# A change to a kernel

A Trainium2 kernel in raw Bass. Each change is traced through the code before it is run; then its result is given, and at the end why.

## The inputs

From the reference program:

~~~python
D_MODEL = 1024
BATCH = 1
SEQ = 512
DEPTH = 1
EPS = 1e-6
NEG_INF = -1e30
FORCE_SCORE = 1e4
N_BRANCH = 3
GMLP_WIDTH = 1024
GMLP_GROUPS = 4
GMLP_GROUP_DIM = GMLP_WIDTH // GMLP_GROUPS
GMLP_CHUNK = 128
NSA_HEADS = 16
NSA_KV_GROUPS = 4
NSA_HEAD_DIM = 64
NSA_HPG = NSA_HEADS // NSA_KV_GROUPS
NSA_Q_WIDTH = NSA_HEADS * NSA_HEAD_DIM
NSA_KV_WIDTH = NSA_KV_GROUPS * NSA_HEAD_DIM
CMP_BLOCK = 32
CMP_STRIDE = 16
CMP_HIDDEN = 256
SEL_BLOCK = 64
SEL_TOP_N = 16
WINDOW = 512
NSA_Q_CHUNK = 64
RNN_WIDTH = 1024
RNN_HEADS = 16
RNN_HEAD_DIM = RNN_WIDTH // RNN_HEADS
CONV_WIDTH = 4
LRU_C = 8.0
D_FF = -(-8 * D_MODEL // (3 * 256)) * 256
IN_SPLITS = (GMLP_WIDTH, GMLP_WIDTH, NSA_Q_WIDTH, 6 * NSA_KV_WIDTH, N_BRANCH * NSA_HEADS, RNN_WIDTH, RNN_WIDTH, N_BRANCH * D_MODEL)
D_IN = sum(IN_SPLITS)
DEPTH_2 = 2
HEAD_DIM = 64
N_HEADS_A = 8
N_HEADS_B = 8
N_KV_HEADS_B = 2
DILATED_BRANCHES = ((128, 1), (512, 4), (2048, 16))
WINDOW_B = 128
REL_BUCKETS = 32
RWKV_HEAD = 64
def setup_inputs(seed=0):
    out = dict(first_inputs(seed))
    for name, value in second_inputs(seed + 1).items():
        if name != "x":
            out[name + "_2"] = value
    return out
def setup_inputs(seed=0):
    import zlib
    import numpy as np
    out = dict(_drawn_inputs(seed))
    spreads = {}
    factors = {'gmlp_ln_b': 2.707,
     'nsa_pe_k': 8.0,
     'rnn_ba': 4.947,
     'rnn_bx': 3.595,
     'attn_sink_2': 8.0,
     'rk_gn_w_2': 2.744,
     'rk_gn_b_2': 6.57,
     'rk_w1_2': 6.127,
     'rk_w2_2': 5.954}
    for name, (base, spread) in spreads.items():
        noise = np.random.default_rng([zlib.crc32(name.encode()), seed]).standard_normal(out[name].shape)
        drawn = base * np.exp(spread * noise) if base else spread * noise
        out[name] = __import__('jax').numpy.asarray(drawn.astype(out[name].dtype))
    for name, factor in factors.items():
        out[name] = (out[name] * factor).astype(out[name].dtype)
    return out
~~~

## The kernel

This version passes the check below. Parts that the changes do not touch are left out, as marked.

~~~python
import math
import numpy as np
import concourse.bass as bass
from concourse import mybir
F32 = mybir.dt.float32
F32R = mybir.dt.float32r
BF16 = mybir.dt.bfloat16
ALU = mybir.AluOpType
ACT = mybir.ActivationFunctionType
AX = mybir.AxisListType
P = 128
S = 512
D = 1024
NB = D // P
QT = S // P
PIECE = 2048
UNIT = 1024
RING = 3
# ... lines 19 to 24 left out
MLP = 4096
# ... lines 26 to 29 left out
CH = 64
NCH = S // CH
# ... lines 32 to 53 left out
PIECES, PIECE0, SPLIT, SPLIT0 = [], {}, [], {}
for _name, _total in STREAM:
    PIECE0[_name] = len(PIECES)
    if _name not in RAW:
        SPLIT0[_name] = len(SPLIT)
# ... lines 59 to 62 left out
GROUP_OF = {n: i for i, names in enumerate(GROUPS) for n in names}
GROUP_END = [max(s for s, (n, _, _) in enumerate(SPLIT) if n in names) + 1 for names in GROUPS]
# ... lines 65 to 78 left out
    def at(self, *event):
        if self.counting:
            return self.values.get(event)
        return self.values[event]
class Lane:
    def __init__(self, name, e, signals):
        self.name, self.e, self.signals, self.met, self.newest = name, e, signals, {}, None
    def wait_ge(self, mark):
        if mark is None or self.signals.counting:
            return
        sem, value = mark
        if self.met.get(sem.name, 0) < value:
            self.met[sem.name] = value
            self.e.wait_ge(sem, value)
    def up(self, name, *events, by=1):
        s = self.signals
        s.counts[name] = s.counts.get(name, 0) + by
        self.newest = (s.semaphore(name), s.counts[name])
        for event in events:
            s.values[event] = self.newest
        return self.newest[0], by
    def mark(self, *event):
        self.signals.values[event] = self.newest
# ... lines 102 to 109 left out
def memory(nc, I, out):
    g = Core()
    g.I, g.out, g.sig = I, out, Signals(nc)
    g.at = g.sig.at
    base = -(-nc.sbuf_base // 64) * 64
    g.psum = [nc.alloc_psum_tensor(f"bank{i}", [P, 512], F32) for i in range(4)]
    g.psum_pair = nc.alloc_psum_tensor("banks4_5", [P, 1024], F32)[:, :]
    g.psum += [g.psum_pair[:, 0:512], g.psum_pair[:, 512:1024]]
    g.psum += [nc.alloc_psum_tensor(f"bank{i}", [P, 512], F32) for i in range(6, 8)]
    g.bank_of, g.bank_last, g.turn, g.rotating = {}, {}, 0, ROT
    def area(name, at, n, dtype=F32):
        assert at + n <= (nc.sbuf_usable_end - base) // 4, (name, at, n)
        return nc.alloc_sbuf_tensor_at(name, [P, n], dtype, offset=base + 4 * at)[:, :]
    def pair(name, at, n):
        return [area(f"{name}_hi", at, n, F32R), area(f"{name}_lo", at + n, n, F32R)]
    def three(ap, b):
        return ap.rearrange("p (a b) -> p a b", b=b)
    def by_tokens(ap):
        return three(ap.rearrange("p a b -> p (a b)"), D)
    def outcome(name, weights, kt, next_norm, next_weights, out, gains, parts, junk=None, turned=None):
        t = Core()
        t.name, t.weights, t.last, t.kt, t.nx, t.next = name, weights, weights[-1], kt, next_norm, next_weights
        t.out, t.gain, t.next_gain, t.parts, t.turned = out, gains[:, 0:D], gains[:, D:2 * D], parts, turned
        t.junk = junk
        return t
    class Shelf:
        def __init__(self, name, at, size):
            self.ap, self.top, self.size = area(name, at, size), 0, size
        def take(self, n):
            a = self.ap[:, self.top:self.top + n]
            self.top += n
            assert self.top <= self.size, (self.top, self.size)
            return a
        def take3(self, a, b):
            return three(self.take(a * b), b)
# ... lines 145 to 148 left out
    W0 = SLOT0 + 6 * UNIT
# ... lines 150 to 154 left out
    g.vec, at = {}, 0
    for name, n in VECS:
        g.vec[name] = g.vec_t[:, at:at + n]
        at += n
    g.ident, g.tri, g.bd, g.bdm = (k.take(P) for _ in range(4))
    g.eps = k.take(4)
# ... lines 161 to 178 left out
    L.pre.nx, L.pre.out, L.pre.next_gain, L.pre.parts, L.pre.turned = "pre_mix", by_tokens(L.yB), L.yC[:, 0:2, :].rearrange(
        "p a b -> p (a b)"), L.hs, None
    L.sqs = L.yA[:, 0:2, :].rearrange("p a b -> p (a b)")
    a = Shelf("nsa", W1, END - W1)
    L.qT = a.take3(NB, S)
    L.ks, L.kw = (a.take3(4, S) for _ in range(2))
# ... lines 185 to 204 left out
    late = [a.take(S) for _ in range(2)]
# ... lines 206 to 221 left out
    high = [area(f"y_hi{j}", at, NB * S, F32R) for j, at in enumerate((W1 + 2 * NB * S, W1))]
    low = [area(f"y_lo{j}", at, NB * S, F32R) for j, at in enumerate([W0 + c * NB * S for c in (2, 3, 4)] + [W1 + NB * S])]
    L.ys = [[high[c % 2], low[c]] for c in range(4)]
# ... lines 225 to 239 left out
    A.qT, A.kT, A.kb = a.take3(NB, S), a.take3(4, S), a.take3(2, S)
# ... lines 241 to 246 left out
    late = [a.take3(QT, S) for _ in range(4)]
# ... lines 248 to 265 left out
        at = W0 + layer * 2 * NB * S
# ... lines 267 to 271 left out
    R = Core()
    g.R = R
    a = Shelf("rwkv", W0, 3 * NB * S + 4 * S)
    R.kv = a.take(2 * NB * S).rearrange("p (a b s) -> p a b s", a=2, s=S)
    R.rT = a.take3(NB, S)
    R.kT, R.vT = R.kv[:, 0], R.kv[:, 1]
    R.hT = R.vT
    R.lw, R.la = a.take(S), a.take(S)
    R.tg = a.take3(2, S)
    W3 = W0 + a.size
    R.mixes = [pair(f"mix{j}", W3 + 2 * j * NB * S, NB * S) for j in range(2)]
    a = Shelf("rwkv_in", W3 + 4 * NB * S, 48 + 3 * S)
    R.own = a.take(48)
    R.raw = [a.take(S) for _ in range(3)]
    R.small = pair("mix_small", W3 + 4 * NB * S + a.size, 3 * S)
    R.kept = three(x_area, S)
    R.AR = [g.slots[(PIECE0["w_ro"] + (j + 1) % 3) % RING].rearrange("p (d c a t) -> p d c a t", d=2, a=2, t=CH) for j in range(3)]
    R.BR = [x_area[:, 2048 * j:2048 * (j + 1)].rearrange("p (a u t) -> p a u t", a=2, t=CH) for j in range(2)]
    a = Shelf("scan_a", SLOT0, 3 * UNIT)
    R.LK = a.take(2048).rearrange("p (a u t) -> p a u t", a=2, t=CH)
    R.X = a.take3(2 * NCH, CH)
    lows = [area(f"scan_low{j}", SLOT0 + 3 * UNIT + (SPLIT0["w_ro"] + j) % 3 * UNIT, UNIT) for j in range(3)]
    R.Y, R.XT = three(lows[0], CH), [three(q, CH) for q in lows[1:]]
    a = Shelf("scan_head", W3 + 2 * NB * S, 2 * NB * S)
    R.eye, R.centre = a.take(CH), a.take(CH)
    R.rm = a.take(S)
    R.wd = [a.take3(2, P) for _ in range(2)]
    R.halves = a.take(48)
    R.w0h, R.a0h, R.ka2, R.omka = R.halves[:, 0:16], R.halves[:, 16:32], R.halves[:, 32:40], R.halves[:, 40:48]
    R.kkh = a.take(8)
    R.kk = a.take(S)
    R.sg, R.ta, R.kd = (a.take3(2, S) for _ in range(3))
    R.e1 = a.take(1056)
    ed = [R.e1[:, 522 * d:522 * d + 522] for d in range(2)]
    R.e0 = three(R.e1[:, 0:1044], 522)[:, :, 1:521].rearrange("p d (c t) -> p d c t", t=65)[:, :, :, 0:CH]
    R.e1s = [three(ed[0][:, 2:522], 65)[:, :, 0:CH], three(ed[1][:, 0:520], 65)[:, :, 0:CH]]
    R.wcs = [a.take3(2, NCH) for _ in range(3)]
    R.BB, R.KB = (a.take3(2, S) for _ in range(2))
    a = Shelf("scan_b", W3, 2 * NB * S)
    R.LM = [a.take3(2 * NCH, CH) for _ in range(2)]
    R.G1, R.TBK = [a.take3(2 * NCH, CH) for _ in range(2)], [a.take3(4 * NCH, CH) for _ in range(2)]
    R.TB, R.TK = [q[:, 0:2 * NCH] for q in R.TBK], [q[:, 2 * NCH:4 * NCH] for q in R.TBK]
    a = Shelf("scan_c", W3 + 4 * NB * S, END - W3 - 4 * NB * S)
    R.wg = [a.take3(2, P) for _ in range(2)]
    R.lm = a.take(2 * 6 * CH).rearrange("p (d l a) -> p d l a", d=2, l=6)
    R.mM = a.take(4 * CH).rearrange("p (d a t) -> p d a t", d=2, a=2)
    assert 48 <= a.top - 16 * CH and a.top <= 48 + 3 * S
    R.TV = [a.take3(NCH, CH) for _ in range(2)]
# ... lines 320 to 327 stand in the diff
    M = g.M[0]
    M.t = outcome("mlp0_out", ("w_m200", "w_m201"), HMLP, "rwkv", "w_rr", M.out, M.gains, None, M.relu, R.hT)
    R.t = outcome("rwkv_out", ("w_ro",), NB, "mlp1", "w_m110", rwkv_out, rwkv_gains, g.M[1].hs)
# ... lines 331 to 333 left out
def cols(parts, k):
    return [p[:, k * S:(k + 1) * S] for p in parts]
def bank(g, pe, key, i=None):
    if i is None:
        i = g.turn % g.rotating
        g.turn += 1
    if i in g.bank_last:
        pe.wait_ge(g.at("drained", g.bank_last[i]))
    g.bank_last[i] = key
    g.bank_of[key] = i
    return g.psum[i]
def filled(g, lane, key):
    lane.wait_ge(g.at("filled", key))
    return g.psum[g.bank_of[key]]
def fence(g, lane, phase):
    for other in ("pe", "act", "dve", "pool"):
        lane.wait_ge(g.at("end", phase, other))
def end(g, lane, phase):
    g.sig.values[("end", phase, lane.name)] = lane.newest
def raw_unit(g, s):
# ... lines 354 to 359 stand in the diff
    piece, raw = raw_unit(g, s)
    act.wait_ge(g.at("landed", piece))
    if s >= 3:
        act.wait_ge(g.at("unit_read", s - 3))
    act.e.activation(halves(g, s)[0], raw, ACT.Copy).then_inc(*act.up("act_unit_high", ("high", s)))
def low_unit(g, lane, s):
    piece, raw = raw_unit(g, s)
    hi, lo = halves(g, s)
    lane.wait_ge(g.at("high", s))
    lane.e.tensor_tensor(lo, raw, hi.bitcast(F32), ALU.subtract).then_inc(*lane.up(f"{lane.name}_unit_low", ("low", s)))
def first_units(name):
    s = SPLIT0[name]
    return range(s, min(s + 3, GROUP_END[GROUP_OF[name]]))
def gemm_steps(name, kt, blocks):
    last = GROUP_END[GROUP_OF[name]]
    for nb in blocks:
        late = []
        for n in range(nb * kt, (nb + 1) * kt):
            if n % 8 == 7 and SPLIT0[name] + n // 8 + 3 < last:
                if n < (nb + 1) * kt - 1:
                    yield "unit", SPLIT0[name] + n // 8 + 3
                else:
                    late = [("unit", SPLIT0[name] + n // 8 + 3)]
        yield "block", nb
        yield from late
def token_steps(name, sets):
    last = GROUP_END[GROUP_OF[name]]
# ... lines 387 to 394 left out
def pe_gemm(g, pe, name, kt, blocks, part, ready, reads=False, after=None):
    for nb in blocks:
        key = (name, nb)
        ps = bank(g, pe, key)
# ... lines 399 to 420 left out
def pe_token_gemm(g, pe, name, sets, part, ready):
    for n in range(sets):
        banks = [bank(g, pe, (name, (n, qt))) for qt in range(QT)]
        for k in range(NB):
            s = SPLIT0[name] + (n * NB + k) // 2
            hi, lo = (q[:, (k % 2) * 512:(k % 2) * 512 + 512] for q in halves(g, s))
            pe.wait_ge(g.at("high", s))
            pe.wait_ge(g.at("low", s))
            for qt, ps in enumerate(banks):
                for event in ready(k, qt):
                    pe.wait_ge(g.at(*event))
                xh, xl = (p[:, qt * P:(qt + 1) * P] for p in part(k))
# ... lines 433 to 444 left out
def out_steps(name, kt, last):
    for f in range(2 * kt):
        s = SPLIT0[name] + f // 2 + 3
        if f % 2 and s < GROUP_END[GROUP_OF[name]]:
            yield "unit", s
        if f == kt - 1 or (f == 2 * kt - 1 and not last):
            for q in range(QT):
# ... lines 452 to 458 stand in the diff
        for k, q in [(k, q) for k in range(kt - late) for q in range(QT)] + [(k, q) for q in range(QT) for k in range(kt - late, kt)]:
            if late and t.nx and q == QT - 1 and k in (kt - late + 2, kt - 1):
                pe_turn(g, pe, t, int(k == kt - 1))
            f = n * kt + k
            s = SPLIT0[name] + f // 2
            hi, lo = (w[:, half_of(f % 2)] for w in halves(g, s))
            xh, xl = (x[:, q * P:(q + 1) * P] for x in part(k))
# ... lines 466 to 471 left out
            pe.e.matmul(ps[:, :], xh, lo, start=False, stop=False, skip_group_check=True)
            m = pe.e.matmul(ps[:, :], xl, hi, start=False, stop=k == kt - 1, skip_group_check=True)
            if k == kt - 1:
                m.then_inc(*pe.up("pe_block", ("filled", (name, (n, q)))))
            elif f % 2 and q == QT - 1:
# ... lines 477 to 484 stand in the diff
def pe_turn(g, pe, t, q):
    for c in range(2):
        ps = bank(g, pe, ("turned", t.nx, q, c))
        pe.wait_ge(g.at("normed", t.nx, q))
        for j in range(4):
            m = pe.e.transpose(ps[:, j * P:(j + 1) * P], t.out[:, q, (4 * c + j) * P:(4 * c + j + 1) * P], g.ident)
        m.then_inc(*pe.up("pe_turned", ("filled", ("turned", t.nx, q, c))))
# ... lines 492 to 499 left out
    act.e.activation(dst, src, ACT.Square, accum_out=g.st[:, q, n:n + 1]).then_inc(*act.up("act_norm", ("squared", t.name, n, q)))
# ... lines 501 to 519 left out
        high_part(g, act, (t.nx, q, c), turned_block(g, act, t, q, c), [turned_part(t, p, q, c) for p in t.parts])
def dve_turned(g, dve, t, q):
    if t.turned is not None:
        drain_copy(g, dve, ("turned", t.nx, q, 1), t.turned[:, 4:8, q * P:(q + 1) * P], turned_block(g, dve, t, q, 1), ("stream", q, 1))
        return
    for c in range(2):
        low_part(g, dve, (t.nx, q, c), turned_block(g, dve, t, q, c), [turned_part(t, p, q, c) for p in t.parts])
# ... lines 527 to 534 stand in the diff
            act_out_square(g, act, t, *i)
    units = list(first_units(t.next)) if t.next else []
    for q in range(QT):
        act_out_square(g, act, t, 1, q)
        act_out_root(g, act, t, q)
        if not t.nx:
            continue
        if q >= 2:
            act_turned(g, act, t, q - 2)
            act_unit(g, act, units[q - 2])
        act.wait_ge(g.at("stream_new", t.name, q))
        act_pre_root(g, act, t, q)
    if t.nx:
        act_turned(g, act, t, 2)
        act_turned(g, act, t, 3)
        act_unit(g, act, units[2])
def dve_out_sum(g, dve, t, n, q):
    out = t.out[:, q, half_of(n)]
    ps = filled(g, dve, (t.last, (n, q)))
# ... lines 554 to 567 left out
def dve_stream(g, dve, t, q):
# ... lines 569 to 574 left out
    dve.e.scalar_tensor_tensor(x, t.out[:, q, :], g.st[:, q, 4:5], x, ALU.mult, ALU.add).then_inc(
        *dve.up("dve_stream", ("stream_new", t.name, q)))
def dve_normed(g, dve, t, q):
    dve.wait_ge(g.at("root", t.nx, q))
    dve.e.reciprocal(g.st[:, q, 7:8], g.st[:, q, 6:7]).then_inc(*dve.up("dve_norm"))
# ... lines 580 to 587 stand in the diff
            dve_out_sum(g, dve, t, *i)
        else:
# ... lines 590 to 592 left out
    units = list(first_units(t.next)) if t.next else []
# ... lines 594 to 609 left out
def pool_gains(g, pool, t):
    for dst, name in ((t.gain, t.name), (t.next_gain, t.nx)):
        if name:
            pool.e.dma_start(dst, g.I["gains"][GAINS[name], :].partition_broadcast(P)).then_inc(
                *pool.up("gains_landed", ("gains", t.name), by=16))
# ... lines 615 to 621 left out
    for what, i in out_steps(t.weights[0], t.kt, False):
# ... lines 623 to 627 left out
def high_part(g, act, key, src, part):
    act.e.activation(part[0], src, ACT.Copy).then_inc(*act.up("act_part_high", ("part_high", key)))
def low_part(g, lane, key, src, part):
    lane.wait_ge(g.at("part_high", key))
    lane.e.tensor_tensor(part[1], src, part[0].bitcast(F32), ALU.subtract).then_inc(
        *lane.up(f"{lane.name}_part_low", ("part_low", key)))
def split_events(key):
    return ("part_high", key), ("part_low", key)
def drain_copy(g, lane, key, dst, src, *events, last=True):
    events = events + ((("drained", key),) if last else ())
    if lane.name == "act":
        return lane.e.activation(dst, src, ACT.Copy).then_inc(*lane.up("act_drained", *events))
    return lane.e.tensor_copy(dst, src).then_inc(*lane.up("dve_drained", *events))
# ... lines 641 to 654 left out
        ps = bank(g, pe, ("mixed", fb))
# ... lines 656 to 665 left out
    units = first_units("w_v")
# ... lines 667 to 677 left out
    for what, i in token_steps("w_v", 2):
# ... lines 679 to 681 left out
        half, qt = i
# ... lines 683 to 685 left out
    for what, i in gemm_steps("w_u", NB, range(NB)):
# ... lines 687 to 703 left out
    units = first_units("w_v")
# ... lines 705 to 715 left out
    for what, i in token_steps("w_v", 2):
        if what == "unit":
            low_unit(g, dve, i)
    for half in range(2):
# ... lines 720 to 730 left out
    for what, i in gemm_steps("w_u", NB, range(NB)):
# ... lines 732 to 746 left out
        ps = filled(g, dve, ("mixed", fb))
# ... lines 748 to 754 left out
    L, I = g.L1, g.I
# ... lines 756 to 774 left out
    ps = bank(g, pe, "gates")
    for event in split_events("gate_w"):
        pe.wait_ge(g.at(*event))
    for k in range(NB):
        xh, xl = cols(L.hs, k)
# ... lines 780 to 785 left out
    ps = bank(g, pe, "gates_t")
# ... lines 787 to 792 left out
    what, half = nb // 2, nb % 2
# ... lines 794 to 807 left out
    for what, i in gemm_steps("w_q", NB, range(NB)):
# ... lines 809 to 817 left out
    for what, i in gemm_steps("w_kv", NB, range(8)):
# ... lines 819 to 823 left out
    ps = filled(g, act, "gates_t")
# ... lines 825 to 2047 left out
def pe_heads(pe, out, left, right, start=True, stop=True, cross=0):
    for h in range(2):
        rows, to = slice(64 * h, 64 * h + 64), slice(64 * (h ^ cross), 64 * (h ^ cross) + 64)
        m = pe.e.matmul(out[to], left[rows], right[rows], start=start, stop=stop, skip_group_check=True)
    return m
# ... lines 2053 to 2056 left out
def pe_quarter(pe, out, left, right, frm, to, start=True, stop=True):
    rows, into = slice(64 * frm, 64 * frm + 64), slice(64 * to, 64 * to + 64)
    return pe.e.matmul(out[into], left[rows], right[rows], start=start, stop=stop, skip_group_check=True)
def block(ps, n):
    return ps[:, n * CH:(n + 1) * CH]
# ... lines 2062 to 2084 left out
ORDER = {"pe": "mmmaatmahramarmamratmmamhammahamrtammamamaamamatamaahmmaamaram",
         "act": "tthtttrrmrrmthrthmmhhtmmhhtmmhmmmrmmmahhhmmhhmmmmmmm",
         "dve": "ammmmmammamhaatamamaahmmattarrttammhahaharhaammahahahahmmatmhahhaa",
# ... lines 2088 to 2094 stand in the diff
                next(running[k], None)
        for rest in running.values():
            for _ in rest:
                pass
# ... lines 2099 to 2394 left out
def pool_middle(g, pool, b):
    R, o = g.R, b % 2
    def masked(level, d):
# ... lines 2398 to 2421 left out
def pe_advance(g, pe, b):
    R, o = g.R, b % 2
    AR, BR, XT, G1, TB, TK, TV = R.AR[b % 3], R.BR[o], R.XT[o], R.G1[o], R.TB[o], R.TK[o], R.TV[o]
    before, answer, change = ([g.psum[4 + k][:, j * CH:(j + 1) * CH] for k in range(2)] for j in range(3))
    O = [g.psum[6 + d] for d in range(2)]
    for i in range(NCH):
# ... lines 2428 to 2440 stand in the diff
        if i:
            pe.wait_ge(g.at("u", b, i))
        else:
            for j in range(2):
                pe.wait_ge(g.at("g1", b, j))
                pe.wait_ge(g.at("xt", b, 5, j))
                pe.wait_ge(g.at("tv", b, j))
            for d in range(2):
                pe.wait_ge(g.at("tbk", b, d, 0))
# ... lines 2450 to 2471 stand in the diff
    steps = g.psum_pair.rearrange("p (k x) -> p k x", k=2)
    before, answer, change = (steps[:, :, j * CH:(j + 1) * CH] for j in range(3))
    dve.wait_ge(g.at("wc", b))
    for i in range(NCH):
# ... lines 2476 to 2487 left out
        if i < NCH - 1:
# ... lines 2489 to 2491 left out
            for d in range(2):
                c = (i, NCH - 1 - i)[d]
                new = change[:, 1 - c % 2, :]
                if i:
                    dve.e.scalar_tensor_tensor(R.Sb[:, d, :], new, wc[:, d, c:c + 1], R.Sw[:, d, :], ALU.mult, ALU.add).then_inc(
                        *dve.up("dve_advance", ("state", b, i)))
                else:
# ... lines 2499 to 2508 stand in the diff
    pe.wait_ge(g.at("wg", b))
    pe.e.matmul(ps[:, :], g.R.wg[b % 2][:, d, :], g.R.tg[:, d, :], start=True, stop=True, skip_group_check=True).then_inc(
        *pe.up("pe_tail", ("filled", ("o_gate", b, d))))
# ... lines 2512 to 2519 left out
def y_part(g, b):
    return ("w_ro", b), g.R.rT[:, b, :], cols(g.R.ys, b)
def act_tail(g, act, b):
    R = g.R
    act.wait_ge(g.at("advanced", b))
    if b:
        act.wait_ge(g.at("o_sum", b - 1))
        high_part(g, act, *y_part(g, b - 1))
    for d in range(2):
# ... lines 2529 to 2534 stand in the diff
        elif b:
            act.wait_ge(g.at("o_scaled", b - 1, 1))
        act.e.activation(R.sq, R.oS[:, d, :], ACT.Square).then_inc(*act.up("act_tail", ("o_square", b, d)))
        yield
        act.e.activation(R.sq, filled(g, act, ("variance", b, d))[:, :], ACT.Ln, bias=g.eps[:, 1:2]).then_inc(
            *act.up("act_tail", ("drained", ("variance", b, d))))
        yield
        act.wait_ge(act.newest)
        act.e.activation(R.sq, R.sq, ACT.Exp, scale=-0.5).then_inc(*act.up("act_tail", ("o_root", b, d)))
        yield
def dve_tail(g, dve, b):
    R = g.R
    for d in range(2):
# ... lines 2548 to 2553 stand in the diff
    yield
    dve.wait_ge(g.at("o_bonus", b))
    for d in range(2):
        ps = filled(g, dve, ("o_gate", b, d))
        dve.e.scalar_tensor_tensor(R.oS[:, d, :], R.oS[:, d, :], g.vec["gn_b"][:, b:b + 1], ps[:, :], ALU.add, ALU.mult).then_inc(
            *dve.up("dve_tail", ("o_gated", b), ("drained", ("o_gate", b, d))))
        yield
def pool_tail(g, pool, b):
# ... lines 2562 to 2566 left out
    pool.e.tensor_tensor(R.rT[:, b, :], R.oS[:, 0, :], R.oS[:, 1, :], ALU.add).then_inc(*pool.up("pool_tail", ("o_sum", b)))
    yield
def first_head(head, first):
    return lambda b: head(b) if b else first
def pe_scan(g, pe, first):
    fence(g, pe, "rwkv_in")
# ... lines 2573 to 2585 stand in the diff
    dve.e.tensor_scalar(R.w0h, g.vec["w0"], 0.5, None, ALU.mult).then_inc(*dve.up("dve_head"))
    dve.e.tensor_scalar(R.a0h, g.vec["a0"], 0.5, None, ALU.mult).then_inc(*dve.up("dve_head"))
    dve.e.tensor_scalar(R.ka2, g.vec["k_a"], 0.5, None, ALU.mult).then_inc(*dve.up("dve_head"))
    dve.e.tensor_scalar(R.omka, g.vec["k_a"], -0.5, 1.0, ALU.mult, ALU.add).then_inc(*dve.up("dve_head"))
    dve.e.tensor_scalar(R.kkh, g.vec["k_k"], 0.5, None, ALU.mult).then_inc(*dve.up("dve_head", ("scan_set",)))
def dve_scan(g, dve, first):
    fence(g, dve, "rwkv_in")
    dve.wait_ge(g.at("scan_consts"))
# ... lines 2594 to 2662 stand in the diff
    pe.wait_ge(g.at("ident"))
    pe_front(g, pe)
# ... lines 2665 to 2674 left out
    first = pe_head(g, pe, 0)
# ... lines 2676 to 2679 left out
def act_program(g, act):
# ... lines 2681 to 2691 left out
    first = act_head(g, act, 0)
# ... lines 2693 to 2696 left out
def dve_program(g, dve):
# ... lines 2698 to 2708 left out
    first = dve_head(g, dve, 0)
# ... lines 2710 to 2713 left out
def pool_program(g, pool):
# ... lines 2715 to 2725 left out
    first = pool_head(g, pool, 0)
# ... lines 2727 to 2730 left out
def sp_scan(g, sp):
    R = g.R
    src = g.I["rk2"].rearrange("p (a n) -> p a n", a=4)
    def load(b, name, dst, a):
        sp.e.dma_start(dst[b % 2], src[:, a:a + 2, b * P:(b + 1) * P]).then_inc(*sp.up(f"{name}_landed{b % 2}", (name, b), by=16))
    sp.wait_ge(g.at("filled", ("w_rk", NB - 1)))
    for b in range(2):
        load(b, "wd", R.wd, 0)
    fence(g, sp, "rwkv_in")
    for b in range(2):
        load(b, "wg", R.wg, 2)
    for b in range(2, NB):
        sp.wait_ge(g.at("wd_read", b - 2))
        load(b, "wd", R.wd, 0)
# ... lines 2745 to 2760 stand in the diff
                    sp.wait_ge(g.at("high", s))
# ... lines 2762 to 2771 stand in the diff
        sp.e.dma_start(g.out[q * P:(q + 1) * P, :], g.x[:, q, :]).then_inc(*sp.up("out_stored", ("out",), by=16))
    sp.wait_ge(g.at("out"))
def program(nc, I, out):
    g = memory(nc, I, out)
    engines = (("pe", pe_program), ("act", act_program), ("dve", dve_program), ("pool", pool_program), ("sp", sp_program))
# ... lines 2777 to 2882 left out
def kernel(**inputs):
# ... lines 2884 to 2890 left out
    I["scratch"] = nc.dram_tensor("scratch", (16, 1024), F32, kind="Internal").ap()
# ... lines 2892 to 2895 left out
~~~

## The check

Each version is built for the chip and then run in the instruction-level simulator with its race detector on. The run must end, and the outputs must be finite and agree with the reference within bounds. A version can fail by a data race, a semaphore race, a deadlock, NaN or inf, wrong values, a read of memory that it has not written, or a refusal by the build. The simulator fills memory that was never written with NaN and refuses most reads of bytes that still belong to an earlier tile.

## Change 1, to the kernel above

~~~diff
--- before.py
+++ after.py
@@ -320,8 +320,14 @@
     R.U, R.SA, R.Sb, R.Sw = (a.take3(2, CH) for _ in range(4))
     R.oS, R.sq = a.take3(2, S), a.take(S)
     R.ys = pair("rwkv_y", W0, NB * S)
-    a = Shelf("rwkv_out", W3 + 2 * NB * S, 2 * D + QT * D)
-    rwkv_gains, rwkv_out = a.take(2 * D), a.take3(QT, D)
+    heads_at = W3 + 2 * NB * S
+    R.apart = {0: pair("ro_unit0", heads_at + 1208 + S, UNIT), 2: pair("ro_unit2", W3 + 4 * UNIT, UNIT), 3: pair("ro_unit3", W3, UNIT)}
+    R.apart[7] = R.apart[2]
+    R.sqs = [R.sq, R.KB[:, 1, :]]
+    late_rates = area("last_gate", W0 + 3 * NB * S, 2 * S)
+    R.gates = {NB - 2: R.kd, NB - 1: three(late_rates, S)}
+    a = Shelf("rwkv_out", heads_at, 2 * D + QT * D)
+    rwkv_out, rwkv_gains = a.take3(QT, D), a.take(2 * D)
     L.t = outcome("merge", ("w_o",), NB, "pre_ffn", "w_fi0", by_tokens(L.yA), L.yB[:, 0:4, :].rearrange("p a b -> p (a b)"), F.hs)
     F.t = outcome("ffn", ("w_fo0", "w_fo1"), HFF, "attn", "w_a2", ffn_out, ffn_gains, A.hs, F.sg)
     A.t = outcome("attn_out", ("w_ao",), NB, "mlp0", "w_m100", attn_out, attn_gains, g.M[0].hs)
@@ -354,6 +360,8 @@
     name, piece, off = SPLIT[s]
     return piece, g.slots[piece % RING][:, off:off + UNIT]
 def halves(g, s):
+    if s - SPLIT0["w_ro"] in g.R.apart:
+        return g.R.apart[s - SPLIT0["w_ro"]]
     j = s % 3
     return [q[:, j * UNIT:(j + 1) * UNIT] for q in g.split]
 def act_unit(g, act, s):
@@ -452,7 +460,7 @@
                 yield "block", (f // kt, q)
 def half_of(n):
     return slice(n * 512, n * 512 + 512)
-def pe_out_gemm(g, pe, name, kt, part, ready, t=None, beside=None):
+def pe_out_gemm(g, pe, name, kt, part, ready, t=None):
     for n in range(2):
         banks = [bank(g, pe, (name, (n, q))) for q in range(QT)]
         late = LATE if t and n else 0
@@ -477,8 +485,6 @@
                 m.then_inc(*pe.up("pe_part"))
             if f % 2 and q == QT - 1:
                 pe.mark("unit_read", s)
-            if beside and n == 0 and q == QT - 1:
-                beside(k)
     if t and t.nx:
         for q in (2, 3):
             pe_turn(g, pe, t, q)
@@ -527,8 +533,8 @@
         dve.mark("drained", ("turned", t.nx, q, c))
 def turned_events(nx, k):
     return [(part, (nx, q, k // 4)) for q in range(QT) for part in ("part_high", "part_low")]
-def act_out(g, act, t):
-    for what, i in out_steps(t.last, t.kt, True):
+def act_out(g, act, t, steps=None):
+    for what, i in steps or out_steps(t.last, t.kt, True):
         if what == "unit":
             act_unit(g, act, i)
         else:
@@ -580,8 +586,8 @@
     dve.wait_ge(dve.newest)
     dve.e.scalar_tensor_tensor(t.out[:, q, :], g.x[:, q, :], g.st[:, q, 7:8], t.next_gain, ALU.mult, ALU.mult).then_inc(
         *dve.up("dve_normed", ("normed", t.nx, q)))
-def dve_out(g, dve, t):
-    for what, i in out_steps(t.last, t.kt, True):
+def dve_out(g, dve, t, steps=None):
+    for what, i in steps or out_steps(t.last, t.kt, True):
         if what == "unit":
             low_unit(g, dve, i)
         elif t.junk:
@@ -2088,7 +2094,7 @@
          "pool": "mmrmmmmmmmrtmmmttmhhmmhah"}
 def stages(lane, head, rows, middle, advance, tail):
     plan = {"a": (advance, 0), "t": (tail, -1), "h": (head, 2), "m": (middle, 1), "r": (rows, 1)}
-    for b in range(-2, NB):
+    for b in range(-2, NB - 1):
         running = {k: stage(b + ahead) for k, (stage, ahead) in plan.items() if stage and 0 <= b + ahead < NB}
         for k in ORDER[lane.name]:
             if k in running:
@@ -2428,13 +2434,14 @@
         at = [(d, (i, NCH - 1 - i)[d]) for d in range(2)]
         heads = [(d, c, h, slot(d, c, h)) for d, c in at for h in range(2)]
         if i:
+            pe.wait_ge(g.at("o_added", b, i - 1))
             pe.wait_ge(g.at("state", b, i - 1))
             (d, c), (e, f) = at
             pe_heads(pe, before[d], AR[:, d, c, 0, :], R.Sb[:, d, :], stop=False, cross=1)
             pe_heads(pe, block(O[e], f), R.Sb[:, e, :], AR[:, e, f, 1, :], stop=False)
-            pe_heads(pe, block(O[d], c), R.Sb[:, d, :], AR[:, d, c, 1, :], stop=False)
             pe_heads(pe, before[e], AR[:, e, f, 0, :], R.Sb[:, e, :], stop=False, cross=1).then_inc(
                 *pe.up("pe_advance", ("filled", ("as", b, i))))
+            pe_heads(pe, block(O[d], c), R.Sb[:, d, :], AR[:, d, c, 1, :], stop=False).then_inc(*pe.up("pe_advance", ("o_begun", b, i)))
         elif b:
             pe.wait_ge(g.at("o_copied", b - 1))
         yield
@@ -2450,22 +2457,24 @@
                 pe.wait_ge(g.at("tbk", b, d, 1))
                 pe.wait_ge(g.at("masked_products", b, d))
         for d, c, h, n in heads:
-            pe_quarter(pe, answer[h], XT[:, 8 * d + c, :], R.U[:, d, :] if i else G1[:, 8 * d + c, :], 1 - h, c % 2,
-                       start=i == 0, stop=False)
+            m = pe_quarter(pe, answer[h], XT[:, 8 * d + c, :], R.U[:, d, :] if i else G1[:, 8 * d + c, :], 1 - h, c % 2,
+                           start=i == 0, stop=False)
+        m.then_inc(*pe.up("pe_advance", ("filled", ("sa", b, i))))
+        if i:
+            pe.wait_ge(g.at("o_begun", b, i))
+        for d, c, h, n in heads:
+            pe_quarter(pe, block(O[d], c), TV[:, n % 8, :], BR[:, 1, n, :], c % 2, h, start=i == 0, stop=False)
+        yield
+        pe.wait_ge(g.at("sa", b, i))
         if i < NCH - 1:
             for d, c, h, n in heads:
                 pe_quarter(pe, change[1 - c % 2], TK[:, n, :], TV[:, n % 8, :], c % 2, h, start=False, stop=False)
-        for d, c, h, n in heads:
-            m = pe_quarter(pe, block(O[d], c), TV[:, n % 8, :], BR[:, 1, n, :], c % 2, h, start=i == 0, stop=False)
-        m.then_inc(*pe.up("pe_advance", ("filled", ("sa", b, i))))
-        yield
-        pe.wait_ge(g.at("sa", b, i))
+            for d, c, h, n in heads:
+                m = pe_quarter(pe, change[1 - c % 2], TB[:, n, :], R.SA[:, h, :], c % 2, h, start=False)
+            m.then_inc(*pe.up("pe_advance", ("filled", ("ds", b, i))))
         for d, c, h, n in heads:
             m = pe_quarter(pe, block(O[d], c), R.SA[:, h, :], BR[:, 0, n, :], c % 2, h, start=False)
-        if i < NCH - 1:
-            for d, c, h, n in heads:
-                m = pe_quarter(pe, change[1 - c % 2], TB[:, n, :], R.SA[:, h, :], c % 2, h, start=False)
-        m.then_inc(*pe.up("pe_advance", ("advanced", b), ("o_read", b, i), ("filled", ("ds", b, i))))
+        m.then_inc(*pe.up("pe_advance", ("advanced", b), ("o_added", b, i)))
         yield
 def dve_advance(g, dve, b):
     R, o, wc = g.R, b % 2, g.R.wcs[b % 3]
@@ -2499,10 +2508,10 @@
                     dve.e.tensor_scalar(R.Sb[:, d, :], new, wc[:, d, c:c + 1], None, ALU.mult).then_inc(
                         *dve.up("dve_advance", ("state", b, i)))
         yield
-def pe_variance(g, pe, b, d, i=None):
+def pe_variance(g, pe, b, d, i=None, sq=None):
     ps = bank(g, pe, ("variance", b, d), i)
     pe.wait_ge(g.at("o_square", b, d))
-    pe.e.matmul(ps[:, :], g.bdm, g.R.sq, start=True, stop=True, skip_group_check=True).then_inc(
+    pe.e.matmul(ps[:, :], g.bdm, g.R.sq if sq is None else sq, start=True, stop=True, skip_group_check=True).then_inc(
         *pe.up("pe_tail", ("filled", ("variance", b, d))))
 def pe_gate(g, pe, b, d, i=None):
     ps = bank(g, pe, ("o_gate", b, d), i)
@@ -2529,6 +2538,8 @@
         act.e.activation(R.oS[:, d, :], g.psum[6 + d][:, :], ACT.Copy).then_inc(*act.up("act_tail", ("o_copied", b)))
         yield
     for d in range(2):
+        if d and b == NB - 3:
+            act_ro_unit(g, act, 0)
         act.wait_ge(g.at("o_copied", b))
         if d:
             act.wait_ge(g.at("o_scaled", b, 0))
@@ -2548,6 +2559,8 @@
         dve.wait_ge(g.at("o_root", b, d))
         dve.e.tensor_tensor(R.oS[:, d, :], R.oS[:, d, :], R.sq, ALU.mult).then_inc(*dve.up("dve_tail", ("o_scaled", b, d)))
         yield
+    if b == NB - 3:
+        low_unit(g, dve, SPLIT0["w_ro"])
     dve.wait_ge(g.at("o_scaled", b, 1))
     dve.e.scalar_tensor_tensor(R.oS, R.oS, g.vec["gn_w"][:, b:b + 1], R.kv[:, :, b, :], ALU.mult, ALU.add).then_inc(
         *dve.up("dve_tail", ("o_bonus", b)))
@@ -2573,13 +2586,14 @@
     g.rotating = SCAN_ROT
     stages(pe, first_head(lambda b: pe_head(g, pe, b), first), lambda b: pe_rows(g, pe, b), lambda b: pe_middle(g, pe, b),
            lambda b: pe_advance(g, pe, b), lambda b: pe_tail(g, pe, b))
+    pe_last(g, pe)
     g.rotating = ROT
     end(g, pe, "scan")
 def act_scan(g, act, first):
     fence(g, act, "rwkv_in")
     stages(act, first_head(lambda b: act_head(g, act, b), first), lambda b: act_rows(g, act, b), lambda b: act_middle(g, act, b),
            None, lambda b: act_tail(g, act, b))
-    end(g, act, "scan")
+    act_last(g, act)
 def dve_scan_set(g, dve):
     R = g.R
     dve.wait_ge(g.at("filled", ("w_rk", NB - 1)))
@@ -2594,69 +2608,268 @@
     dve.wait_ge(g.at("x_kept"))
     stages(dve, first_head(lambda b: dve_head(g, dve, b), first), lambda b: dve_rows(g, dve, b), lambda b: dve_middle(g, dve, b),
            lambda b: dve_advance(g, dve, b), lambda b: dve_tail(g, dve, b))
-    end(g, dve, "scan")
+    dve_last(g, dve)
 def pool_scan(g, pool, first):
     fence(g, pool, "rwkv_in")
     pool.wait_ge(g.at("scan_consts"))
     pool.wait_ge(g.at("x_kept"))
     stages(pool, first_head(lambda b: pool_head(g, pool, b), first), None, lambda b: pool_middle(g, pool, b),
            None, lambda b: pool_tail(g, pool, b))
+    pool_last(g, pool)
+def pe_ro(g, pe, n, k, q, first, last):
+    R, f = g.R, n * NB + k
+    key, s = ("w_ro", (n, q)), SPLIT0["w_ro"] + f // 2
+    ps = bank(g, pe, key, 4 * n + q) if k == first else g.psum[4 * n + q]
+    hi, lo = (w[:, half_of(f % 2)] for w in halves(g, s))
+    xh, xl = (x[:, q * P:(q + 1) * P] for x in cols(R.ys, k))
+    pe.wait_ge(g.at("high", s))
+    pe.wait_ge(g.at("low", s))
+    for event in split_events(("w_ro", k)):
+        pe.wait_ge(g.at(*event))
+    pe.e.matmul(ps[:, :], xh, hi, start=k == first, stop=False, skip_group_check=True)
+    pe.e.matmul(ps[:, :], xh, lo, start=False, stop=False, skip_group_check=True)
+    m = pe.e.matmul(ps[:, :], xl, hi, start=False, stop=k == last, skip_group_check=True)
+    m.then_inc(*pe.up("pe_ro", *((("filled", key),) if k == last else ())))
+def pe_first_half(g, pe, k, *blocks):
+    for q in blocks:
+        pe_ro(g, pe, 0, k, q, 0, NB - 1)
+def pe_second_half(g, pe, q, *ks):
+    for k in ks:
+        pe_ro(g, pe, 1, k, q, 4, NB - 1)
+def pe_ro_read(g, pe, unit):
+    pe.mark("unit_read", SPLIT0["w_ro"] + unit)
+def pe_last(g, pe):
+    R, b = g.R, NB - 1
+    advance = pe_advance(g, pe, b)
+    def steps(n):
+        for _ in range(n):
+            next(advance)
+    for d in range(2):
+        pe_gate(g, pe, b - 1, d, 2 + d)
+    pe_first_half(g, pe, 0, 0, 1)
+    steps(2)
+    pe_first_half(g, pe, 1, 0)
+    steps(1)
+    pe_first_half(g, pe, 1, 1)
+    steps(1)
+    pe_variance(g, pe, b - 1, 0, 2)
+    steps(1)
+    pe_variance(g, pe, b - 1, 1, 3, R.sqs[1])
+    steps(1)
+    pe_first_half(g, pe, 2, 0)
+    steps(1)
+    pe_first_half(g, pe, 2, 1)
+    steps(1)
+    pe_gate(g, pe, b, 0, 2)
+    steps(1)
+    pe_gate(g, pe, b, 1, 3)
+    steps(1)
+    pe_first_half(g, pe, 3, 0)
+    steps(1)
+    pe_first_half(g, pe, 3, 1)
+    for k, q in [(k, q) for k in range(2) for q in (2, 3)]:
+        steps(1)
+        pe_first_half(g, pe, k, q)
+    pe_ro_read(g, pe, 0)
+    for k, q in [(k, q) for k in range(2, 4) for q in (2, 3)]:
+        steps(1)
+        pe_first_half(g, pe, k, q)
+    pe_ro_read(g, pe, 1)
+    for q in range(QT):
+        steps(1)
+        pe_first_half(g, pe, 4, q)
+    for _ in advance:
+        pass
+def pe_rwkv_out(g, pe):
+    R, b, t = g.R, NB - 1, g.R.t
+    pe_first_half(g, pe, 5, 0, 1)
+    pe_variance(g, pe, b, 0, 6)
+    pe_first_half(g, pe, 5, 2, 3)
+    pe_ro_read(g, pe, 2)
+    pe_variance(g, pe, b, 1, 7, R.sqs[1])
+    pe_first_half(g, pe, 6, 0, 1, 2, 3)
+    for q in range(QT):
+        pe_second_half(g, pe, q, 4, 5)
+    pe_ro_read(g, pe, 6)
+    for q in (2, 3):
+        pe_second_half(g, pe, q, 0, 1)
+    pe_first_half(g, pe, 7, 0, 1, 2, 3)
+    pe_ro_read(g, pe, 3)
+    for q in (0, 1):
+        pe_second_half(g, pe, q, 0, 1, 2, 3, 6, 7)
+    pe_ro_read(g, pe, 4)
+    pe_second_half(g, pe, 2, 2, 3, 6, 7)
+    g.turn = 0
+    pe_second_half(g, pe, 3, 2, 3)
+    pe_ro_read(g, pe, 5)
+    pe_turn(g, pe, t, 0)
+    pe_second_half(g, pe, 3, 6)
+    pe_turn(g, pe, t, 1)
+    pe_second_half(g, pe, 3, 7)
+    pe_ro_read(g, pe, 7)
+    for q in (2, 3):
+        pe_turn(g, pe, t, q)
+    end(g, pe, "rwkv_out")
+def ro_free(unit):
+    b = NB - 1
+    turned = ("filled", ("xt", b, 5, 1))
+    return {0: (("bb", b), ("kb", b)), 1: (turned, ("advanced", b - 1)), 2: (("advanced", b - 1),), 3: (turned,),
+            4: (("unit_read", SPLIT0["w_ro"] + 1),), 5: (("advanced", b),), 6: (turned,), 7: (("unit_read", SPLIT0["w_ro"] + 2),)}[unit]
+def act_ro_unit(g, act, unit):
+    s = SPLIT0["w_ro"] + unit
+    piece, raw = raw_unit(g, s)
+    act.wait_ge(g.at("landed", piece))
+    for event in ro_free(unit):
+        act.wait_ge(g.at(*event))
+    act.e.activation(halves(g, s)[0], raw, ACT.Copy).then_inc(*act.up("act_unit_high", ("high", s)))
+def act_gate_copy(g, act, b, d):
+    key = ("o_gate", b, d)
+    drain_copy(g, act, key, g.R.gates[b][:, d, :], filled(g, act, key)[:, :], ("gate_kept", b, d))
+def act_roots_of(g, act, b):
+    sqs = g.R.sqs
+    for d in range(2):
+        act.e.activation(sqs[d], filled(g, act, ("variance", b, d))[:, :], ACT.Ln, bias=g.eps[:, 1:2]).then_inc(
+            *act.up("act_tail", ("drained", ("variance", b, d))))
+    yield
+    for d in range(2):
+        act.wait_ge(g.at("drained", ("variance", b, d)))
+        act.e.activation(sqs[d], sqs[d], ACT.Exp, scale=-0.5).then_inc(*act.up("act_tail", ("o_root", b, d)))
+    yield
+def act_last(g, act):
+    R, b = g.R, NB - 2
+    act.wait_ge(g.at("o_sum", b - 1))
+    high_part(g, act, *y_part(g, b - 1))
+    act.wait_ge(g.at("advanced", b))
+    for d in range(2):
+        act.e.activation(R.oS[:, d, :], g.psum[6 + d][:, :], ACT.Copy).then_inc(*act.up("act_tail", ("o_copied", b)))
+    act_ro_unit(g, act, 1)
+    act.wait_ge(g.at("o_copied", b))
+    for event in (("o_scaled", b - 1, 1), ("filled", ("products", b + 1, 1, 1, 1)), ("tokens", b + 1)):
+        act.wait_ge(g.at(*event))
+    for d in range(2):
+        act.e.activation(R.sqs[d], R.oS[:, d, :], ACT.Square).then_inc(*act.up("act_tail", ("o_square", b, d)))
+    act.wait_ge(g.at("filled", ("bonus", b + 1, 1)))
+    for d in range(2):
+        act_gate_copy(g, act, b, d)
+    roots = act_roots_of(g, act, b)
+    next(roots)
+    for d in range(2):
+        act_gate_copy(g, act, b + 1, d)
+    act_ro_unit(g, act, 2)
+    next(roots)
+    act_ro_unit(g, act, 3)
+    act_ro_unit(g, act, 6)
+    act.wait_ge(g.at("o_sum", b))
+    high_part(g, act, *y_part(g, b))
+    end(g, act, "scan")
+def act_rwkv_out(g, act):
+    R, b = g.R, NB - 1
+    act.wait_ge(g.at("advanced", b))
+    act.e.activation(R.oS[:, 0, :], g.psum[6][:, :], ACT.Copy).then_inc(*act.up("act_tail", ("o_copied", b, 0)))
+    act.wait_ge(act.newest)
+    act.e.activation(R.sqs[0], R.oS[:, 0, :], ACT.Square).then_inc(*act.up("act_tail", ("o_square", b, 0)))
+    roots = act_roots_of(g, act, b)
+    next(roots)
+    act_ro_unit(g, act, 4)
+    next(roots)
+    act_ro_unit(g, act, 5)
+    act.wait_ge(g.at("o_sum", b))
+    high_part(g, act, *y_part(g, b))
+    act_ro_unit(g, act, 7)
+    fence(g, act, "scan")
+    act_out(g, act, R.t, [("block", (0, q)) for q in range(QT)])
+    end(g, act, "rwkv_out")
+def dve_last_scaled(g, dve, b, d):
+    R = g.R
+    dve.wait_ge(g.at("o_root", b, d))
+    dve.e.tensor_tensor(R.oS[:, d, :], R.oS[:, d, :], R.sqs[d], ALU.mult).then_inc(*dve.up("dve_tail", ("o_scaled", b, d)))
+def dve_last_bonus(g, dve, b):
+    R = g.R
+    dve.wait_ge(g.at("o_scaled", b, 1))
+    dve.e.scalar_tensor_tensor(R.oS, R.oS, g.vec["gn_w"][:, b:b + 1], R.kv[:, :, b, :], ALU.mult, ALU.add).then_inc(
+        *dve.up("dve_tail", ("o_bonus", b)))
+def dve_last_gated(g, dve, b, d):
+    R = g.R
+    dve.wait_ge(g.at("o_bonus", b))
+    dve.wait_ge(g.at("gate_kept", b, d))
+    dve.e.scalar_tensor_tensor(R.oS[:, d, :], R.oS[:, d, :], g.vec["gn_b"][:, b:b + 1], R.gates[b][:, d, :], ALU.add, ALU.mult).then_inc(
+        *dve.up("dve_tail", ("o_gated", b)))
+def dve_last_sum(g, dve, b):
+    R = g.R
+    dve.wait_ge(g.at("o_gated", b))
+    dve.e.tensor_tensor(R.rT[:, b, :], R.oS[:, 0, :], R.oS[:, 1, :], ALU.add).then_inc(*dve.up("dve_tail", ("o_sum", b)))
+def dve_last(g, dve):
+    b, s = NB - 2, SPLIT0["w_ro"]
+    advance = dve_advance(g, dve, b + 1)
+    def steps(n):
+        for _ in range(n):
+            next(advance)
+    steps(3)
+    low_unit(g, dve, s + 1)
+    steps(9)
+    low_unit(g, dve, s + 2)
+    steps(1)
+    dve_last_scaled(g, dve, b, 0)
+    steps(1)
+    dve_last_scaled(g, dve, b, 1)
+    steps(1)
+    dve_last_bonus(g, dve, b)
+    steps(1)
+    dve_last_gated(g, dve, b, 0)
+    steps(1)
+    dve_last_gated(g, dve, b, 1)
+    steps(1)
+    dve_last_sum(g, dve, b)
+    steps(1)
+    low_unit(g, dve, s + 3)
+    steps(1)
+    low_part(g, dve, *y_part(g, b))
+    steps(1)
+    low_unit(g, dve, s + 6)
+    for _ in advance:
+        pass
+    end(g, dve, "scan")
+def dve_rwkv_out(g, dve):
+    R, b, s = g.R, NB - 1, SPLIT0["w_ro"]
+    dve.wait_ge(g.at("advanced", b))
+    dve.wait_ge(g.at("o_sum", b - 1))
+    dve.e.tensor_copy(R.oS[:, 1, :], g.psum[7][:, :]).then_inc(*dve.up("dve_tail", ("o_copied", b, 1)))
+    dve.wait_ge(dve.newest)
+    dve.wait_ge(g.at("o_scaled", b - 1, 1))
+    dve.e.tensor_tensor(R.sqs[1], R.oS[:, 1, :], R.oS[:, 1, :], ALU.mult).then_inc(*dve.up("dve_tail", ("o_square", b, 1)))
+    low_unit(g, dve, s + 4)
+    for d in range(2):
+        dve_last_scaled(g, dve, b, d)
+    dve_last_bonus(g, dve, b)
+    for d in range(2):
+        dve_last_gated(g, dve, b, d)
+    dve_last_sum(g, dve, b)
+    low_part(g, dve, *y_part(g, b))
+    low_unit(g, dve, s + 5)
+    low_unit(g, dve, s + 7)
+    fence(g, dve, "scan")
+    for half in range(2):
+        dve.wait_ge(g.at("x_back", half))
+    dve_out(g, dve, R.t, [("block", (0, q)) for q in range(QT)])
+    end(g, dve, "rwkv_out")
+def pool_x_back(g, pool, half):
+    q = slice(2 * half, 2 * half + 2)
+    pool.e.dma_start(g.x[:, q, :], g.I["kept_x"][2 * half * P:(2 * half + 2) * P, :].rearrange("(q p) d -> p q d", p=P)).then_inc(
+        *pool.up(f"x_back_landed{half}", ("x_back", half), by=16))
+def pool_last(g, pool):
+    b = NB - 2
+    low_part(g, pool, *y_part(g, b - 1))
+    pool.wait_ge(g.at("advanced", b))
+    pool_x_back(g, pool, 0)
     end(g, pool, "scan")
-def pe_rwkv_out(g, pe):
-    R, b = g.R, NB - 1
-    g.turn = 0
-    def beside(k):
-        if k == 0:
-            pe_variance(g, pe, b, 0, 4)
-        if k == 1:
-            pe.wait_ge(g.at("o_copied", b))
-            for d in range(2):
-                pe_gate(g, pe, b, d, 6 + d)
-        if k == 2:
-            pe_variance(g, pe, b, 1, 5)
-    pe_out_gemm(g, pe, "w_ro", NB, lambda k: cols(R.ys, k), lambda k: split_events(("w_ro", k)), R.t, beside=beside)
-    end(g, pe, "rwkv_out")
-def first_ro_units():
-    units = list(first_units("w_ro"))
-    return units[0:2], units[2]
-def act_rwkv_out(g, act):
-    units, late = first_ro_units()
-    for event in (("filled", ("g1", NB - 1, 1)), ("masked", NB - 1, 5, 0), ("masked", NB - 1, 5, 1),
-                  ("advanced", NB - 2)):
-        act.wait_ge(g.at(*event))
-    for s in units:
-        act_unit(g, act, s)
-    tail = act_tail(g, act, NB - 1)
-    next(tail)
-    act_unit(g, act, late)
-    for _ in tail:
-        pass
-    act.wait_ge(g.at("o_sum", NB - 1))
-    high_part(g, act, *y_part(g, NB - 1))
-    fence(g, act, "scan")
-    act_out(g, act, g.R.t)
-    end(g, act, "rwkv_out")
-def dve_rwkv_out(g, dve):
-    R, (_, late) = g.R, first_ro_units()
-    low_unit(g, dve, late)
-    for _ in dve_tail(g, dve, NB - 1):
-        pass
-    dve.wait_ge(dve.newest)
-    dve.e.tensor_tensor(R.rT[:, NB - 1, :], R.oS[:, 0, :], R.oS[:, 1, :], ALU.add).then_inc(*dve.up("dve_tail", ("o_sum", NB - 1)))
-    dve.wait_ge(dve.newest)
-    low_part(g, dve, *y_part(g, NB - 1))
-    fence(g, dve, "scan")
-    dve.wait_ge(g.at("x_back"))
-    dve_out(g, dve, R.t)
-    end(g, dve, "rwkv_out")
 def pool_rwkv_out(g, pool):
-    units, _ = first_ro_units()
-    for s in units:
-        low_unit(g, pool, s)
+    b = NB - 1
+    pool.wait_ge(g.at("landed", PIECE0["w_ro"] + 2))
+    for event in (("advanced", b), ("state", b, NCH - 2), ("o_gated", b - 1)):
+        pool.wait_ge(g.at(*event))
+    pool_gains(g, pool, g.R.t)
+    pool_x_back(g, pool, 1)
     fence(g, pool, "scan")
-    pool.e.dma_start(g.x, g.I["kept_x"].rearrange("(q p) d -> p q d", p=P)).then_inc(*pool.up("x_landed", ("x_back",), by=16))
-    low_part(g, pool, *y_part(g, NB - 2))
-    pool_gains(g, pool, g.R.t)
     pool_out(g, pool, g.R.t)
     end(g, pool, "rwkv_out")
 def pe_program(g, pe):
@@ -2745,16 +2958,22 @@
         if b >= 4:
             sp.wait_ge(g.at("wg_read", b - 4))
             load(b - 2, "wg", R.wg, 2)
-    for b in range(NB - 2, NB):
-        sp.wait_ge(g.at("wg_read", b - 2))
-        load(b, "wg", R.wg, 2)
+    sp.wait_ge(g.at("wg_read", NB - 4))
+    load(NB - 2, "wg", R.wg, 2)
+    yield
+    sp.wait_ge(g.at("wg_read", NB - 3))
+    load(NB - 1, "wg", R.wg, 2)
 def sp_program(g, sp):
     for q in range(QT):
         sp.e.dma_start(g.x[:, q, :], g.I["x"][q * P:(q + 1) * P, :]).then_inc(*sp.up(f"x_first_landed{q}", ("x_loaded", q), by=16))
     units = {}
     for s, (_, piece, _) in enumerate(SPLIT):
         units.setdefault(piece, []).append(s)
-    for i, (name, a, n) in enumerate(PIECES):
+    order, ro = list(range(len(PIECES))), PIECE0["w_ro"]
+    order[ro:ro + 5] = [ro, ro + 1, ro + 3, ro + 4, ro + 2]
+    gates = sp_scan(g, sp)
+    for i in order:
+        name, a, n = PIECES[i]
         if i >= RING:
             if i - RING in units:
                 for s in units[i - RING]:
@@ -2762,10 +2981,12 @@
                     sp.wait_ge(g.at("low", s))
             else:
                 sp.wait_ge(g.at("raw_read", i - RING))
-        if i == PIECE0["w_ro"]:
-            sp_scan(g, sp)
-        if 0 <= i - PIECE0["w_ro"] < RING:
-            sp.wait_ge(g.at("advanced", NB - RING + i - PIECE0["w_ro"]))
+        if i == ro:
+            next(gates)
+        if i == ro + 1:
+            next(gates, None)
+        if 0 <= i - ro < RING:
+            sp.wait_ge(g.at("advanced", NB - RING + i - ro))
         sp.e.dma_start(g.slots[i % RING][:, 0:n], g.I[name][:, a:a + n]).then_inc(*sp.up(f"weights_landed{i % RING}", ("landed", i), by=16))
     for q in range(QT):
         sp.wait_ge(g.at("stream_new", "mlp1_out", q))
~~~

### Trace

1. Hunks in order.
 - Memory: `R.apart` gives w_ro units 0, 2, 3 and 7 their own pairs; adds `R.sqs`, `R.gates`; swaps `rwkv_out` and `rwkv_gains`.
 - `halves` dispatches on `R.apart`; `beside` goes; `act_out`/`dve_out` take `steps`; `stages` stops at b=6.
 - `pe_advance`: the order of matmuls on banks 4–7, new events `o_begun`, `o_added`; `o_read` removed.
 - Tails: unit 0 is split during tail 5.
 - New `*_last` and `*_rwkv_out` on four engines: advance 7, tails 6 and 7, and the w_ro product on banks 0–7.
 - SP: `sp_scan` becomes a generator; pieces run ro, ro+1, ro+3, ro+4, ro+2.

2. Addresses. `scan_head` offsets: eye/centre 128, rm 640, wd 1152, halves 1200, kkh 1208, kk 1720, sg 2744, ta 3768, kd 4792, e1 5848, wcs 5896, BB 6920, KB 7944. Unit 0 at `heads_at + 1208 + S` = 1720..3768 is exactly sg and ta. `scan_b`: LM 0..2048, G1 to 4096, TBK[0] 4096..6144. Unit 3 lies on both LM, units 2 and 7 on TBK[0]. `late_rates` is lw and la. All within existing areas, so space does not grow.

3. Are those bytes free? Unit 2 waits `("advanced", 6)`, the last user of the even TBK. Unit 7 waits `unit_read` of unit 2, marked after first-half k=5 on all four q. Unit 0 waits bb and kb of head 7, emitted in iteration 5; tail 5 runs in iteration 6. Unit 3 waits `("filled", ("xt", 7, 5, 1))`. Whether every reader of sg, ta, LM and LK precedes these events lies in left-out lines; nothing printed contradicts it.

4. Ordinary split slots: unit 1 and 4 share (s+1)%3, whose low is XT[0]; unit 5's low is XT[1]; unit 6's is Y. XT[0] serves b=6: unit 1 waits advanced 6. XT[1] serves b=7: unit 5 waits advanced 7. Unit 4 waits unit_read 1, marked after k=2,3 on q=2,3. Next group's s+8, s+9, s+10 wait unit_read 5, 6, 7. Unit 5 (n=1, k=2,3) is last read by q=3 just before `pe_ro_read(g, pe, 5)`; s+10 takes unit 4's slot and unit 7's mark is later on PE. Closed.

5. Advance, PSUM bits. At i=0 `start=i == 0` on answer clears each 64-row half of banks 4 and 5; at i>0 the `before` heads start and clear. Change is start=False at both TK and TB: TK overwrites, TB adds. Moving TK behind the `sa` wait keeps it before the next clear, because the next heads wait `state`. O[d] holds one open block at a time. Values are unchanged.

6. Does the new order let two row tiles write one bank together? The Trainium skill's PSUM page says different row tiles may not access one bank at the same time and software must synchronise them. O heads use row tile h; TV uses tile c%2. Between them stands `pe.wait_ge(g.at("o_begun", b, i))`. TV to SA has no wait, but both use `c % 2` for a given O[d]: same tile. SA to the next heads is covered by `o_added`. In banks 4/5, answer uses 1-h per bank, separated by u and sa. TK and TB share c%2, and c for d=0 and d=1 have opposite parity, hence different banks. Closed.

7. Does DVE overwrite operands early? The sa increment now precedes TV, and DVE writes SA only after sa, which follows the previous SA reads in PE program order. `ds` now precedes O's SA product; DVE then writes Sb, already read by both O heads of that i. Whether an unseen line still asks for `o_read` cannot be told.

8. Step counts. Each i in `pe_advance` has three printed yields, 24 in all. `pe_last` takes 2+9=11 by `pe_first_half(g, pe, 3, 1)`, then 4+4+4: 23. `dve_last` takes 3+9+9=21; some of that generator's lines are left out, but the passing ORDER string calls it 25 times, as PE's does. No StopIteration is visible.

9. Banks 2 and 3 in `pe_last`: gate 6, variance 6, gate 7, then w_ro (0,2),(0,3). Each `bank(...)` waits the previous drained mark: `act_gate_copy` for gate 6, Ln for the variance, `act_gate_copy` for gate 7. ACT emits squares 6, gate copies 6, Ln 6, gate copies 7: the same order. No cycle.

10. DVE against ACT: `low_unit(s + 2)` after 12 DVE steps needs ACT's unit 2, after gate 7 copies, which PE issues after 9 steps (i up to 2). DVE has served i up to 3. Scaled, bonus, gated, sum 6 follow; ACT needs o_sum 6 only after issuing units 3 and 6. PE's k=4 needs unit 2 only. No cycle.

11. SP: ro waits advanced 5, while ACT in tail 5 waits landed ro; SP needs wg_read 4 before it. ro+1 needs wg_read 5 and advanced 6. ro+3 needs units 0,1 split; ro+4 units 2,3; ro+2 needs advanced 7, hence nothing before it waits for units 4 or 5. Semaphores are per slot, and each slot's pieces stay in order. AR[1] for b=7 is slot ro+2, guarded by advanced 7.

12. Tail 7: ACT copies bank 6, DVE bank 7, so no bank is shared. `pe_variance(g, pe, b, 0, 6)` waits o_square, which follows that copy. Bank 6 then takes w_ro (1,2) after `drained` of the variance. Banks 4/5 follow sa(7), which PE waited. Second half starts with k=4 and ends with 7 for every q: `start=k == first` and `filled` agree.

13. Is R.sqs safe? KB[:,1] is written after products 7 and tokens 7; sqs[0] for 7 after ACT waited o_sum 6; DVE's sqs[1] after its o_scaled(6,1). R.kd is overwritten after bonus 7 filled and kb.

14. Overlays: gains now 4096..6144 cover part of kd, e1, wcs, part of BB. The Pool DMA waits o_gated 6, state(7,6) and advanced 7: wc's last read is at i=6. The out area 0..4096 covers unit 0, whose reads end in `pe_last`; writers fence on scan. x half 0 is BR[0] (b=6), half 1 BR[1] (b=7): waits advanced 6 and 7; DVE waits both `x_back` marks.

15. Does `end(g, pool, "scan")` naming a DMA semaphore lose Pool's low_part 5? PE itself waits `part_low` 5, so its result is ordered there, and w_ro's fill follows.

16. Turn 0 waits normed 0, needing (1,0) filled and g.turn=0 banks 0,1 drained; q=3's k=6,7 come after. Normed 1 needs (1,1), already issued. ACT's s+8 waits unit_read 5, marked before turn 0. No wait leads back.

17. Weighing: no fault is met in the printed lines. The riskiest new access is the split into bytes still used by the scan (units 0, 1 and 3), closed by `act.wait_ge(g.at(*event))` over `ro_free`, subject to unseen middle readers. The lesser risk is a leftover `o_read` lookup. The forecast is a pass.

Verdict before the run: it passes the check (chance of passing: 77 in 100).

### Result

The version passed the check. It also gave the right result on a Trainium2 chip.

## Why change 1 passed

A near version failed with a semaphore race:

~~~text
SemaphoreRace: Pool (I-27606) waits for semaphore $181 x_landed >= 32, which can be met by Pool (I-27593) (incremented it to 32) and also by Pool (I-27600) (incremented it to 48): on hardware the wait may pass after either.
~~~

From that version to this one:

~~~diff
--- before.py
+++ after.py
@@ -2856,5 +2856,5 @@
     q = slice(2 * half, 2 * half + 2)
     pool.e.dma_start(g.x[:, q, :], g.I["kept_x"][2 * half * P:(2 * half + 2) * P, :].rearrange("(q p) d -> p q d", p=P)).then_inc(
-        *pool.up("x_landed", ("x_back", half), by=16))
+        *pool.up(f"x_back_landed{half}", ("x_back", half), by=16))
 def pool_last(g, pool):
     b = NB - 2
~~~

Rule, behind the message: a wait must not be satisfiable by an increment that it did not count, unless that increment is ordered after the wait or after the increments that the wait counted. The DMA page agrees: while two DMAs in flight share one semaphore, a wait for the first can pass before it has fully landed.

The riskiest place is the restore of x in halves. `pool_last` issues half 0, then `end(g, pool, "scan")` records its mark as Pool's `newest`. `pool_rwkv_out` issues half 1, and only then runs `fence(g, pool, "scan")`, which also waits on Pool's own mark. So when that wait runs, both DMAs may be in flight.

In the near version both halves raised `x_landed`. Half 0 brought it to 32 (likely I-27593), half 1 to 48 (likely I-27600), and the wait for 32, I-27606, is likely that fence. Partial completions of half 1 could help fill the 32. Here `pool.up(f"x_back_landed{half}", ("x_back", half), by=16)` gives each half its own semaphore, so half 1 cannot meet half 0's wait. DVE's two `x_back` waits are separated likewise. The old kernel restored x by a single DMA, issued after the fence.

The simulator pass shows the remaining orderings held there; the chip run gave the right result.

The trace in hindsight. Steps 14 and 15 come nearest: 14 orders the two halves' bytes and DVE's waits, 15 sees that Pool's scan mark names a DMA semaphore. Neither asks whether half 1's increment can meet half 0's wait, which the near run shows to be the risk; step 11's "Semaphores are per slot" covers only the weights.

Step 6's "TV to SA has no wait" is false: `pe.wait_ge(g.at("sa", b, i))` stands there, though its chain starts before the TV products; the shared row tile `c % 2` is what closes it.

Steps 3, 7, 8 and 10 rested partly on left-out lines (readers of sg, ta and LM; `o_read`; DVE's yields). The pass settles those doubts for this build.

To carry over. When one DMA is split in two and both may be in flight, check that each part has its own semaphore if any wait is for the first part alone, and look for later waits on the first part's mark, including a phase fence in which the issuing engine waits on itself.
